# A change to a kernel

A Trainium2 kernel in raw Bass. Each change is traced through the code before it is run; then its result is given, and at the end why.

## The inputs

From the reference program:

~~~python
D_MODEL = 2048
BATCH = 1
SEQ = 256
DEPTH = 2
N_A_LAYERS = DEPTH // 2
N_B_LAYERS = DEPTH - N_A_LAYERS
RWKV_HEAD = 64
RWKV_HEADS = D_MODEL // RWKV_HEAD
D_DECAY_LORA = max(32, int(round(1.8 * D_MODEL ** 0.5 / 32)) * 32)
D_AAA_LORA = max(32, int(round(1.8 * D_MODEL ** 0.5 / 32)) * 32)
D_GATE_LORA = max(32, int(round(0.6 * D_MODEL ** 0.8 / 32)) * 32)
GN_EPS = 64e-5
MOBA_HEAD_DIM = 128
MOBA_HEADS = D_MODEL // MOBA_HEAD_DIM
MOBA_BLOCK = 256
MOBA_TOPK = 3
MOBA_Q_CHUNK = 32
NEG = -1e30
D_FF = ((8 * D_MODEL // 3 + 255) // 256) * 256
ALPHA = (2 * DEPTH) ** 0.25
BETA = (8 * DEPTH) ** -0.25
LN_EPS = 1e-5
kernel_name = "yoco_rwkv7_moba_deepnorm"
_drawn_inputs = setup_inputs
def setup_inputs(seed: int = 0) -> dict:
    key = jax.random.key(seed)
    ks = iter(jax.random.split(key, 40))
    f32 = jnp.float32
    D, F, H, N = D_MODEL, D_FF, RWKV_HEADS, RWKV_HEAD
    A, Bn = N_A_LAYERS, N_B_LAYERS
    HD = MOBA_HEADS * MOBA_HEAD_DIM
    def dense(shape, fan_in, scale=1.0):
        return jax.random.normal(next(ks), shape, f32) * (scale * fan_in ** -0.5)
    def noise(shape, s):
        return jax.random.normal(next(ks), shape, f32) * s
    ratio = jnp.arange(D, dtype=f32) / (D - 1)
    w0_base = -6.0 + 5.0 * ratio ** 0.85 + 0.5
    return {
        "x": jax.random.normal(next(ks), (BATCH, SEQ, D), f32),
        "a_mix": jax.random.uniform(next(ks), (A, 6, D), f32, 0.1, 0.9),
        "a_w_r": dense((A, D, D), D),
        "a_w_k": dense((A, D, D), D),
        "a_w_v": dense((A, D, D), D),
        "a_w_o": dense((A, D, D), D, BETA),
        "a_w0": w0_base[None, :] + noise((A, D), 0.1),
        "a_w1": dense((A, D, D_DECAY_LORA), D, 0.1),
        "a_w2": dense((A, D_DECAY_LORA, D), D_DECAY_LORA, 0.1),
        "a_a0": noise((A, D), 0.1),
        "a_a1": dense((A, D, D_AAA_LORA), D, 0.1),
        "a_a2": dense((A, D_AAA_LORA, D), D_AAA_LORA, 0.1),
        "a_g1": dense((A, D, D_GATE_LORA), D),
        "a_g2": dense((A, D_GATE_LORA, D), D_GATE_LORA),
        "a_k_k": 0.85 + noise((A, D), 0.02),
        "a_k_a": 1.0 + noise((A, D), 0.02),
        "a_r_k": -0.04 + noise((A, H, N), 0.02),
        "a_lnx_w": 1.0 + noise((A, D), 0.02),
        "a_lnx_b": noise((A, D), 0.02),
        "kv_w_k": dense((D, HD), D),
        "kv_w_v": dense((D, HD), D),
        "b_w_q": dense((Bn, D, HD), D),
        "b_w_o": dense((Bn, HD, D), HD, BETA),
        "ffn_w_gate": dense((DEPTH, D, F), D),
        "ffn_w_up": dense((DEPTH, D, F), D),
        "ffn_w_down": dense((DEPTH, F, D), F, BETA),
        "ln1_w": 1.0 + noise((DEPTH, D), 0.02),
        "ln1_b": noise((DEPTH, D), 0.02),
        "ln2_w": 1.0 + noise((DEPTH, D), 0.02),
        "ln2_b": noise((DEPTH, D), 0.02),
    }
def setup_inputs(seed=0):
    import zlib
    import numpy as np
    out = dict(_drawn_inputs(seed))
    spreads = {}
    factors = {'a_w1': 8.0,
     'a_w2': 8.0,
     'a_a0': 5.771,
     'a_a1': 8.0,
     'a_a2': 8.0,
     'a_k_k': 8.0,
     'a_k_a': 8.0,
     'a_r_k': 7.811,
     'a_lnx_w': 8.0,
     'a_lnx_b': 8.0}
    for name, (base, spread) in spreads.items():
        noise = np.random.default_rng([zlib.crc32(name.encode()), seed]).standard_normal(out[name].shape)
        drawn = base * np.exp(spread * noise) if base else spread * noise
        out[name] = __import__('jax').numpy.asarray(drawn.astype(out[name].dtype))
    for name, factor in factors.items():
        out[name] = (out[name] * factor).astype(out[name].dtype)
    return out
~~~

## The kernel

This version passes the check below. Parts that the changes do not touch are left out, as marked.

~~~python
from contextlib import ExitStack
import numpy as np
import concourse.bass as bass
from concourse import mybir
F32 = mybir.dt.float32
F32R = mybir.dt.float32r
ALU = mybir.AluOpType
ACT = mybir.ActivationFunctionType
AX = mybir.AxisListType
P = 128
D = 2048
T = 256
TT = T // P
KT = D // P
NB = 512
# ... lines 16 to 19 left out
KC = 2
RING = 4
PLAIN = 2
# ... lines 23 to 103 left out
LANDED = {PH[n][0] + RING + e: e for n in ("up0", "kvq", "up1") for e in range(PLAIN)}
# ... lines 105 to 119 left out
def trunk(nc, x, rows, rwkv_rows, lora, w, consts, ln_rows, y):
    with ExitStack() as ctx:
# ... lines 122 to 136 left out
        raw = sb("raw", [P, RING, KC, NB])
        with ExitStack() as early:
            rec2 = sb("rec2", [P, 8192], stack=early)
        whi = sb("whi", [P, RING, KC, NB], F32R)
# ... lines 141 to 218 left out
        rawf = raw[:].rearrange("p s k n -> p s (k n)").rearrange("p s (k n) -> p s k n", k=FK)
# ... lines 220 to 225 left out
        land = carve(big, 88 * KB, PLAIN, KC, NB)
# ... lines 227 to 239 left out
        raw_landed = [sem(f"raw_landed{s}") for s in range(RING)]
        hi_done, split_done, chunk_used = sem("hi_done"), sem("split_done"), sem("chunk_used")
# ... lines 242 to 283 left out
        def _(sp):
            def chunk(c, s, src):
                if not isinstance(c, int) or c >= RING:
                    sp.wait_ge(split_done, c - (RING - 1))
                sp.dma_start(raw[:, s], src.rearrange("(k p) n -> p k n", p=P)).then_inc(raw_landed[s], 16)
# ... lines 289 to 293 left out
            def stream_first(c0, m, done):
                for ch in range(CJ):
                    rows = m[ch * KC * P:(ch + 1) * KC * P, 0:NB]
                    if c0 + ch in LANDED:
                        s = ch % RING
                        sp.wait_ge(raw_landed[s], (c0 // RING + 1) * 16)
                        sp.wait_ge(chunk_used, done)
                        sp.dma_start(land[:, ch - RING], rows.rearrange("(k p) n -> p k n", p=P)).then_inc(raw_landed[s], 16)
                    else:
                        chunk(c0 + ch, ch % RING, rows)
            def stream_next(c0, m, cs):
                for ch in range(CJ):
                    rows = m[ch * KC * P:(ch + 1) * KC * P, cs]
                    if ch < PLAIN:
                        sp.wait_ge(chunk_used, c0 - CJ + ch + 1)
                        sp.wait_ge(raw_landed[ch], ((c0 + ch) // RING) * 16)
                        sp.dma_start(raw[:, ch], rows.rearrange("(k p) n -> p k n", p=P)).then_inc(raw_landed[ch], 16)
# ... lines 311 to 340 left out
            for n in range(LATE * KT // FK):
                if n == RING:
                    sp.wait_ge(chunk_used, PH["wo"][0])
# ... lines 344 to 354 left out
            for g in range(WHOLE):
                sp.wait_ge(fill_used, LATE * KT // FK - RING + g + 1)
                sp.dma_start(raw[:, g], w["o"][g * KC * P:(g + 1) * KC * P, 0:NB].rearrange("(k p) n -> p k n", p=P)).then_inc(fill_landed[g], 16)
# ... lines 358 to 386 left out
        def _(pool):
# ... lines 388 to 423 left out
            def then(k, ins):
                pstep.up(ins)
                wait_aside(k, pool_step, pstep.now())
            def naturals(g):
# ... lines 428 to 430 left out
                then(5, nc.gpsimd.tensor_tensor(Pe, Pe, Pi, ALU.mult))
# ... lines 432 to 438 left out
            def bonus(g):
# ... lines 440 to 445 left out
                then(2, nc.gpsimd.tensor_tensor(heads(KN_), heads(V_), bsum[:, :, g * 4:(g + 1) * 4].unsqueeze(3).broadcast_to([P, TT, 4, HD]), ALU.mult))
                nc.gpsimd.tensor_tensor(KN_[:, :, cs], KN_[:, :, cs], across(parb[:, g % 2]), ALU.add).then_inc(bonus_set, 1)
            def finish(g):
# ... lines 449 to 452 left out
                then(4, nc.gpsimd.tensor_tensor(yv, yv, across(parw[:, g % 2]), ALU.mult))
                then(5, nc.gpsimd.tensor_tensor(yv, yv, vv, ALU.add))
                nc.gpsimd.tensor_tensor(yv, yv, gv, ALU.mult).then_inc(zz_done, 1)
            naturals(0)
            pool.wait_ge(chunk_used, PH["wo"][0])
# ... lines 458 to 480 left out
            pool.wait_ge(chunk_used, PH["wo"][0] + RING)
# ... lines 482 to 495 left out
            load_wb(1, chunk_used, PH["kvq"][0])
# ... lines 497 to 501 left out
            pool.wait_ge(chunk_used, PH["down1"][0])
# ... lines 503 to 508 left out
        def _(pe):
            mm, tr = nc.tensor.matmul, nc.tensor.transpose
            def chunk(c, ch, parity, kt, hi, lo):
                s = (ch + (CF * parity if kt == FT else 0)) % RING
                pe.wait_ge(split_done, c + (ch + 1))
                for k2 in range(KC):
                    k = ch * KC + k2
                    for t in range(TT):
                        o, tok = ps[:, 2 * parity + t, :], slice(t * P, (t + 1) * P)
                        mm(o, hi[:, k, tok], whi[:, s, k2, :], start=(k == 0), stop=False)
                        mm(o, hi[:, k, tok], wlo[:, s, k2, :], start=False, stop=False)
                        last = mm(o, lo[:, k, tok], whi[:, s, k2, :], start=False, stop=(k == kt - 1))
                last.then_inc(chunk_used, 1)
# ... lines 522 to 525 left out
            def last_job(c, u, kt, hi, lo):
# ... lines 527 to 531 left out
                for t in range(TT):
                    tok = slice(t * P, (t + 1) * P)
                    for ch in range(per - kept, per):
                        s = (ch + (CF if kt == FT else 0)) % RING
                        wh, wl = (held_hi[ch - per + kept], held_lo[ch - per + kept]) if ch < per - RING else (whi[:, s], wlo[:, s])
# ... lines 537 to 543 left out
                        if t == 1:
                            last.then_inc(chunk_used, 1)
# ... lines 546 to 805 left out
            def out_parts(n):
                for _ in range(n):
# ... lines 808 to 811 left out
                    last = mm(ps[:, t, :], zf[:, KC * g + k2, t * P:(t + 1) * P], raw[:, g, k2, :], start=(g == 0 and k2 == 0), stop=False)
# ... lines 813 to 920 left out
            def z_chunk(e):
# ... lines 922 to 926 left out
                for k2 in range(KC):
                    k = ch * KC + k2
                    for t in range(TT):
                        o, tok, s = ps[:, 2 * b + t, :], slice(t * P, (t + 1) * P), e % RING
                        mm(o, ahi[:, k, tok], whi[:, s, k2, :], start=(b == 1 and k == 0), stop=False)
                        mm(o, ahi[:, k, tok], wlo[:, s, k2, :], start=False, stop=False)
                        last = mm(o, alo[:, k, tok], whi[:, s, k2, :], start=False, stop=(k == KT - 1))
                last.then_inc(chunk_used, 1)
# ... lines 935 to 939 left out
            def normed_job(n, name):
# ... lines 941 to 949 left out
                def plain(t, ch):
                    tok = slice(t * P, (t + 1) * P)
                    pe.wait_ge(ln_aff, (n * TT + t) * CJ + ch + 1)
                    pe.wait_ge(raw_landed[ch], (c // RING + 1) * 16)
                    for k2 in range(KC):
                        k = ch * KC + k2
                        last = mm(ps[:, t, :], hF[:, k, tok], raw[:, ch, k2, :], start=(k == 0), stop=False)
                    if t:
                        last.then_inc(chunk_used, 1)
# ... lines 959 to 961 left out
                for ch in range(PLAIN):
# ... lines 963 to 965 left out
                for ch in range(PLAIN):
                    plain(1, ch)
                for ch in range(PLAIN, CJ):
                    pe.wait_ge(ln_hi, n * CJ + ch - PLAIN + 1)
# ... lines 970 to 1041 left out
            def out_chunk(e):
# ... lines 1043 to 1047 left out
                for k2 in range(KC):
                    k = ch * KC + k2
                    for t in range(TT):
                        o, tok, s = ps[:, 2 * b + t, :], slice(t * P, (t + 1) * P), e % RING
                        mm(o, ahi[:, k, tok], whi[:, s, k2, :], start=(k == 0), stop=False)
                        mm(o, ahi[:, k, tok], wlo[:, s, k2, :], start=False, stop=False)
                        last = mm(o, alo[:, k, tok], whi[:, s, k2, :], start=False, stop=(k == KT - 1))
                last.then_inc(chunk_used, 1)
# ... lines 1056 to 1091 left out
        def _(act):
            A = nc.scalar.activation
            def split_hi(c, u, n):
                for ch in range(n):
                    s = (c + ch if isinstance(c, int) else ch) % RING
                    act.wait_ge(raw_landed[s], ((c + ch) // RING + 1 if isinstance(c, int) else u + ch // RING + 1) * 16)
                    src = raw[:, s]
                    if isinstance(c, int) and c + ch in LANDED:
                        src = land[:, LANDED[c + ch]]
                        act.wait_ge(chunk_used, c + ch - LANDED[c + ch] - RING)
                    elif not isinstance(c, int) or c + ch >= RING:
                        act.wait_ge(chunk_used, c + (ch - RING + 1))
                    nc.scalar.copy(whi[:, s], src).then_inc(hi_done, 1)
# ... lines 1105 to 1107 left out
            for g in range(KT // KC):
                act.wait_ge(xt_made, g + 1)
                nc.scalar.copy(xT[:, g * KC:(g + 1) * KC, 1:T + 1], ps[:, g % 3, :].rearrange("p (k t) -> p k t", k=KC)).then_inc(xt_copied, 1)
                if g == 0:
                    act.wait_ge(rows_made, 1)
                    nc.scalar.copy(mixT[:], ps[:, 3, 0:6 * KT]).then_inc(bank_free[0], 1)
                elif g == 3:
                    act.wait_ge(rows_made, 2)
                    nc.scalar.copy(lnT[:], ps[:, 3, 0:P]).then_inc(bank_free[1], 1)
            split_hi(0, 0, RING - 1)
            A(nsmall[:, 1:2], ident[:, 0:1], ACT.Tanh)
            def operand_hi(n, g):
                act.wait_ge(mix_done, n * (KT // KC) + g + 1)
                nc.scalar.copy(ahi[:, g * KC:(g + 1) * KC], xxT[:, g * KC:(g + 1) * KC] if n == 2 else mtmp[:, g % 2]).then_inc(mixhi_done, 1)
# ... lines 1122 to 1124 left out
            nc.scalar.copy(ha[0:LR], ps[0:LR, 5, 0:T]).then_inc(lora1_copied, 1)
# ... lines 1126 to 1135 left out
            def project(c0, n, dst, col=0):
                with act.Fori(0, n // 2) as i:
                    for b in range(2):
                        split_hi(i * (2 * CJ) + (c0 + b * CJ + RING), i * (2 * CJ // RING) + (c0 + b * CJ + RING) // RING, CJ)
                        act.wait_ge(chunk_used, i * (2 * CJ) + (c0 + (b + 1) * CJ))
                        nc.scalar.copy(dst[:, :, bass.ds(i * (2 * NB) + (col + b * NB), NB)], ps[:, 2 * b:2 * b + 2, :]).then_inc(bank_free[b], 1)
# ... lines 1142 to 1152 left out
            def evacuate(c0, b, dst):
                act.wait_ge(chunk_used, c0 + (b + 1) * CJ)
                nc.scalar.copy(dst[:, :, b * NB:(b + 1) * NB], ps[:, 2 * (b % 2):2 * (b % 2) + 2, :]).then_inc(bank_free[b % 2], 1)
# ... lines 1156 to 1183 left out
            def chunk_decays(g):
                act.wait_ge(pc_made, g + 1)
                nc.scalar.copy(PC[:, g % 3].rearrange("p l c -> p (l c)"),
                               ps[:, 2, :].rearrange("p (j c) -> p j c", c=CHUNK)[:, :, CHUNK - 1]).then_inc(pc_set, 1)
            def turned(g, a):
# ... lines 1189 to 1192 left out
                nc.scalar.copy(RI[g % 2][:, a, :, 0:2].rearrange("p j n c -> p n j c"),
# ... lines 1194 to 1196 left out
                nc.scalar.copy(BK[:, a], ps[:, 5 + 2 * a].rearrange("p (n t c) -> p n t c", n=2, t=TT)).then_inc(q["bkT_set"], 1)
            def move(dst, src):
                nc.scalar.copy(dst[half(1)], src[half(0)])
                return nc.scalar.copy(dst[half(0)], src[half(1)])
            def value_part(g, a):
# ... lines 1202 to 1205 left out
                (nc.scalar.copy(dst, src) if a else move(dst, src)).then_inc(q["av_set"], 1)
            def outer(g, l, aside=None):
                act.wait_ge(ixt_made, 5 * g + l)
                if l < 5:
                    nc.scalar.copy(XT[g % 2][:, 0], ps[:, 0, T:2 * T]).then_inc(xt_kept, 1)
# ... lines 1211 to 1214 left out
                else:
                    nc.scalar.copy(XT[g % 2][:, 0], ps[:, 0, T:2 * T])
                    nc.scalar.copy(XT[g % 2][:, 1], ps[:, 2, 0:T]).then_inc(ixt_set, 1)
            def keep(g):
                act.wait_ge(fill_used, (g - EARLY + 1) * (KT // FK))
                nc.scalar.copy(V_[:, :, g * 2 * P:(g + 1) * 2 * P], ps[:, 3, :].rearrange("p (t c) -> p t c", t=TT)).then_inc(fill_copied, 1)
# ... lines 1221 to 1226 left out
            def solutions(g, a):
# ... lines 1228 to 1230 left out
                (nc.scalar.copy(UHW[:, a], src) if a else move(UHW[:, a], src)).then_inc(q["uhw_set"], 1)
            def outputs(g):
                for a in (1, 0):
                    q = lq[a]
                    act.wait_ge(q["y_made"], g + 1)
                    nc.scalar.copy(R_[:, :, (2 * g + a) * P:(2 * g + a + 1) * P].rearrange("p t (h i) -> p h t i", h=2),
                                   ps[:, 4 + 2 * a:6 + 2 * a, 0:P].rearrange("p h (t i) -> p h t i", t=TT)).then_inc(q["y_set"], 1)
            def keep_gate(g):
                act.wait_ge(gate_made, g + 1)
                nc.scalar.copy(L_[:, :, g * 2 * P:(g + 1) * 2 * P], ps[:, 3, :].rearrange("p (t c) -> p t c", t=TT)).then_inc(gate_kept, 1)
            def keep_zt(g, bank):
                act.wait_ge(z_tr, g + 1)
                nc.scalar.copy(zf[:, KC * g:KC * (g + 1)], ps[:, bank, :].rearrange("p (k t) -> p k t", k=KC)).then_inc(zt_kept, 1)
# ... lines 1244 to 1254 left out
                if s == 7:
                    outer(s, 1, lambda: (keep_gate(3), solutions(s - 1, 0)))
                else:
                    outer(s, 1, (lambda: solutions(s - 1, 0)) if s else None)
                if s and more:
                    own_decays(s + 1)
                outer(s, 2)
                if s == 7:
                    keep_gate(4)
                    keep_gate(5)
                if s in (0, 5):
                    keep({0: 4, 5: 6}[s])
                outer(s, 3)
                if s:
                    outputs(s - 1)
                if s == 7:
                    keep_gate(6)
                if more:
                    turned(s + 1, 0)
                outer(s, 4)
                if s == 7:
                    for g, bank in ((0, 4), (1, 6), (2, 5)):
                        keep_zt(g, bank)
                if s == 2:
                    keep(5)
                if more:
                    turned(s + 1, 1)
                if s == 6:
                    keep(7)
                if s == 2:
                    keep_gate(0)
                outer(s, 5)
                if more:
                    first(s + 1)
                if s in (2, 6):
                    keep_gate({2: 1, 6: 2}[s])
                if more:
                    for a in (1, 0):
                        value_part(s + 1, a)
                if s:
                    squares(s - 1)
                if s + 2 < GROUPS:
                    decays(s + 2)
            keep_zt(3, 4)
            for a in (1, 0):
                solutions(GROUPS - 1, a)
            keep_gate(GROUPS - 1)
            outputs(GROUPS - 1)
            c = PH["wo"][0]
            def z_hi(g, src):
                k = slice(g * KC, (g + 1) * KC)
                if g >= WHOLE:
                    act.wait_ge(z_tr, g + 1)
                nc.scalar.copy(ahi[:, k], src).then_inc(zhi_done, 1)
            def z_bank(bank):
                return ps[:, bank, :].rearrange("p (k t) -> p k t", k=KC)
            z_hi(4, z_bank(2))
            z_hi(5, z_bank(3))
            split_hi(c, 0, 1)
            split_hi(c + 1, 0, 1)
            squares(GROUPS - 1)
            z_hi(6, z_bank(6))
            split_hi(c + 2, 0, 1)
            for g in range(WHOLE):
                z_hi(g, zf[:, KC * g:KC * (g + 1)])
            split_hi(c + 3, 0, 10)
            z_hi(7, z_bank(5))
            split_hi(c + 13, 0, len(ZOUT) + (NJ - 2) * CJ - 13)
            def quiet_jobs(c0, n, kt):
                per = kt // KC
                with act.Fori(0, n // 2 - 1) as i:
                    split_hi(i * (2 * per) + (c0 + RING), i * (2 * per // RING) + (c0 + RING) // RING, 2 * per)
                c = c0 + (n - 2) * per + RING
                split_hi(c, c // RING, 2 * per - RING)
            def norm_affine(n, c0):
                def affine(t):
                    for b in range(NJ):
                        act.wait_ge(ln_tr, (n * TT + t) * NJ + b + 1)
                        for k2 in range(4):
                            k = 4 * b + k2
                            ins = A(hF[:, k, t * P:(t + 1) * P], ps[:, 4 + b, k2 * P:(k2 + 1) * P], ACT.Identity,
                                    scale=lnT[:, (n * 2) * KT + k:(n * 2) * KT + k + 1],
                                    bias=lnT[:, (n * 2 + 1) * KT + k:(n * 2 + 1) * KT + k + 1])
                            if t == 0 and k % KC == 0 and k < PLAIN * KC:
                                ins.then_inc(hi_done, 1)
# ... lines 1340 to 1348 stand in the diff
                for ch in range(CHUNKS - 2 * RING, CHUNKS):
                    s, late = ch % RING, ch >= CHUNKS - RING
                    act.wait_ge(raw_landed[s], (ch // RING + 1) * 16)
                    if late:
                        act.wait_ge(chunk_used, ch - 2 * RING + 1)
                    nc.scalar.copy(whi[:, s] if late else held_hi[ch - CHUNKS + 2 * RING], raw[:, s]).then_inc(hi_done, 1)
            def ffn(layer):
                c0, _ = PH[f"up{layer}"]
                u0 = layer * FB
                def hidden_hi(i, f0):
                    act.wait_ge(h_tr, i + 1)
                    A(hThi[:, f0, :], ps[:, 4:6, :].rearrange("p a (k t) -> p (a k) t", k=2), ACT.Copy).then_inc(hhi_done, 1)
                split_hi(c0 + RING, c0 // RING + 1, CJ)
                act.wait_ge(chunk_used, c0 + CJ)
                A(gtmp, ps[:, 0:2, :], ACT.Silu).then_inc(bank_free[0], 1)
                split_hi(c0 + RING + CJ, c0 // RING + 1 + CJ // RING, CJ)
                act.wait_ge(h_done, (1 if layer == 0 else 3) * TT)
                with act.Fori(0, FB - 1) as i:
                    c = i * (2 * CJ) + (c0 + 2 * CJ)
                    u = i * (2 * CJ // RING) + (c0 + 2 * CJ) // RING
                    split_hi(c + RING, u + 1, CJ)
                    act.wait_ge(h_tr, i + (u0 + 1))
                    act.wait_ge(chunk_used, c + CJ)
                    A(gtmp, ps[:, 0:2, :], ACT.Silu).then_inc(bank_free[0], 1)
                    hidden_hi(i + u0, bass.ds(i * 4, 4))
                    split_hi(c + (RING + CJ), u + (1 + CJ // RING), CJ)
                c = PH[f"down{layer}"][0] + RING
                split_hi(c, c // RING, 1)
                hidden_hi(u0 + FB - 1, slice((FB - 1) * 4, FB * 4))
                split_hi(c + 1, c // RING, NJ * CF - RING - 1 - layer * 2 * RING)
            norm_affine(0, PH["up0"][0])
            ffn(0)
            norm_affine(1, PH["kvq"][0])
            c = PH["kvq"][0]
            split_hi(c + RING, c // RING + 1, CJ + 6)
            act.wait_ge(h_done, 2 * TT)
            for b in range(2):
                if b == 1:
                    split_hi(c + RING + CJ + 6, 0, 2)
                act.wait_ge(chunk_used, c + (b + 1) * CJ)
                nc.scalar.copy(Kn[:, :, b * NB:(b + 1) * NB], ps[:, 2 * b:2 * b + 2, :]).then_inc(bank_free[b], 1)
            project(c + 2 * CJ, 2, Kn, 2 * NB)
            project(c + NJ * CJ, NJ, Vn)
            q0 = c + 2 * NJ * CJ
            def keep_q(b):
                act.wait_ge(chunk_used, q0 + (b + 1) * CJ)
                nc.scalar.copy(Qn[:, :, b * NB:(b + 1) * NB], ps[:, 2 * (b % 2):2 * (b % 2) + 2, :]).then_inc(bank_free[b % 2], 1)
            def probs(i):
                sm, mx = Sm[i % 2], asm[i % 2]
                act.wait_ge(nm_set, i + 1)
                for h in range(2):
                    A(sm[:, h, 0:P], sm[:, h, 0:P], ACT.Exp, bias=mx[:, 0, 0, h:h + 1], scale=SCALE, accum_out=mx[:, 1, 0, h:h + 1])
                    last = A(sm[:, h, P:3 * P], sm[:, h, P:3 * P], ACT.Exp, bias=mx[:, 0, 1, h:h + 1], scale=SCALE, accum_out=mx[:, 1, 1, h:h + 1])
                last.then_inc(p_set, 1)
            def keep_pt(i):
                act.wait_ge(pt_made, i + 1)
                nc.scalar.copy(PT[i % 2], ps[:, 4:6, 0:3 * P]).then_inc(pt_set, 1)
            def keep_out(i):
                act.wait_ge(o_made, i + 1)
                if i < KEPT:
                    nc.scalar.copy(okept[:, i], ps[:, 6:8, 0:T]).then_inc(o_kept, 1)
                    return
                act.wait_ge(chunk_used, min(PH["ao"][0], PH["ao"][0] - CJ + i + 1))
                nc.scalar.copy(ahi[:, 2 * i:2 * i + 2], ps[:, 6:8, 0:T]).then_inc(ohi_set, 1)
            def hand_over(i):
                act.wait_ge(chunk_used, PH["ao"][0] - CJ + i + 1)
                nc.scalar.copy(ahi[:, 2 * i:2 * i + 2], okept[:, i]).then_inc(ohi_set, 1)
            A(nsmall[:, 0:1], rstd[:, 0:1], ACT.Exp)
            split_hi(q0 + RING, 0, CJ)
            keep_q(0)
            for p in range(STEPS):
                ahead = q0 + CJ + 4 * p + RING
                split_hi(ahead, 0, 1)
                if p == 5:
                    hand_over(0)
                split_hi(ahead + 1, 0, 1)
                if p:
                    keep_pt(p - 1)
                if p == 5:
                    hand_over(1)
# ... lines 1429 to 1449 left out
        def _(dve):
            V = nc.vector
            step = Count(dve_step)
            def then(ins):
                step.up(ins)
                dve.wait_ge(dve_step, step.now())
            def rsqrt_seed(dst, src, t):
                I32 = mybir.dt.int32
                then(V.tensor_scalar(t.bitcast(I32), src.bitcast(I32), 1, None, ALU.logical_shift_right))
                then(V.tensor_scalar(dst.bitcast(I32), t.bitcast(I32), -1.0, float(0x5F3759DF), ALU.mult, ALU.add))
            def newton(dst, src, t):
                then(V.tensor_tensor(t, dst, dst, ALU.mult))
                then(V.scalar_tensor_tensor(out=t, in0=t, scalar=-0.5, in1=src, op0=ALU.mult, op1=ALU.mult))
                then(V.scalar_tensor_tensor(out=dst, in0=t, scalar=1.5, in1=dst, op0=ALU.add, op1=ALU.mult))
# ... lines 1464 to 1467 left out
            def split_lo(c, n, s0=0):
                for ch in range(n):
                    s = (s0 + ch) % RING
                    dve.wait_ge(hi_done, c + (ch + 1))
                    src = land[:, LANDED[c + ch]] if isinstance(c, int) and c + ch in LANDED else raw[:, s]
                    V.tensor_tensor(wlo[:, s], src, whi[:, s].bitcast(F32), ALU.subtract).then_inc(split_done, 1)
            V.memset(warm, 0.0).then_inc(warm_set, 1)
            then(V.memset(xT[:, :, 0:1], 0.0))
# ... lines 1476 to 1493 left out
            def mix(n, m, g):
                if n:
                    dve.wait_ge(chunk_used, n * NJ * CJ - CJ + g + 1)
# ... lines 1497 to 1506 left out
            def normalise(n, part):
# ... lines 1508 to 1521 left out
                elif part == 1:
# ... lines 1523 to 1525 left out
                    then(last)
                    then(V.tensor_scalar(nr[0], nr[0], 1e-24, None, ALU.max))
                    rsqrt(nr[1], nr[0], nr[2])
                    then(V.tensor_scalar(nr[1], nr[1], -1.0, None, ALU.mult))
                elif part == 2:
                    then(V.scalar_tensor_tensor(out=ntmp, in0=b_, scalar=1.0, in1=k_a, op0=ALU.subtract, op1=ALU.mult))
                    then(V.scalar_tensor_tensor(out=k_, in0=ntmp, scalar=1.0, in1=k_, op0=ALU.add, op1=ALU.mult))
                else:
                    then(by_head(kn, nr[1], ALU.mult))
                    then(V.scalar_tensor_tensor(out=b_, in0=kn, scalar=-1.0, in1=b_, op0=ALU.mult, op1=ALU.mult))
            def bonus(n):
# ... lines 1537 to 1539 left out
                then(V.tensor_tensor(ntmp, K_[:, :, cs], bcast_row(rk), ALU.mult))
                then(V.tensor_tensor(ntmp, ntmp, R_[:, :, cs], ALU.mult))
# ... lines 1542 to 1578 left out
            def blank(g):
# ... lines 1580 to 1582 left out
                then(last)
# ... lines 1584 to 1586 left out
                then(last)
# ... lines 1588 to 1595 left out
            def first_block(g, a):
                q = lq[a]
                dve.wait_ge(q["g_set"], g + 1)
                ins = V.tensor_tensor(XT[g % 2][:, a].rearrange("p (h t c) -> p h t c", h=2, t=TT),
# ... lines 1600 to 1627 left out
            def group_norm(i, part):
# ... lines 1629 to 1634 left out
                if part == 0:
                    for q in lq:
                        dve.wait_ge(q["y_set"], i + 1)
                    then(V.tensor_reduce(gsm[:, 0].rearrange("p (t h) -> p t h", t=TT), heads(yv), AX.X, ALU.add))
                    then(V.tensor_scalar(gsm[:, 1], gsm[:, 0], 1.0 / HD, None, ALU.mult))
                elif part == 1:
                    V.tensor_tensor(heads(yv), heads(yv), per_head(gsm[:, 1]), ALU.subtract).then_inc(y_centred, 1)
                elif part == 2:
                    dve.wait_ge(y_squared, i + 1)
                    then(V.tensor_reduce(gsm[:, 0].rearrange("p (t h) -> p t h", t=TT), heads(y_sq), AX.X, ALU.add))
                    then(V.tensor_scalar(gsm[:, 2], gsm[:, 0], 1.0 / HD, GN_EPS, ALU.mult, ALU.add))
# ... lines 1646 to 1653 left out
            dve.wait_ge(chunk_used, PH["wo"][0])
# ... lines 1655 to 1712 left out
            def finish(g):
# ... lines 1714 to 1716 left out
                then(V.tensor_tensor(yv, yv, bcast_row(parw[:, g % 2]), ALU.mult))
                then(V.tensor_tensor(yv, yv, vv, ALU.add))
# ... lines 1719 to 1723 left out
            group_norm(GROUPS - 1, 0)
            group_norm(GROUPS - 1, 1)
            split_lo(c + 1, 1, 1)
            z_lo(6, z_bank(6))
            split_lo(c + 2, 1, 2)
            for g in range(WHOLE):
                z_lo(g, zf[:, KC * g:KC * (g + 1)])
            for n in range(2, 6):
                split_lo(c + n + 1, 1, (n + 1) % RING)
                group_norm(GROUPS - 1, n)
            dve.wait_ge(y_normed, GROUPS)
            split_lo(c + 7, 1, 7 % RING)
            finish(GROUPS - 1)
            split_lo(c + 8, 5)
            z_lo(7, z_bank(5))
            def residual(c0, kt, n):
                per = kt // KC
                done = [c0 + (b + 1) * per for b in range(NJ)]
                if n in (0, 2):
                    order = (ZOUT, OUT)[n // 2]
                    done = [c0 + 1 + max(e for e, (b, _) in enumerate(order) if b == 0)] + [c0 + len(order) + m * per for m in range(3)]
                at = c0 + RING + {0: 9, 1: 1, 2: 2 * CJ - RING, 3: 1}[n]
                ends = [n + RING for n in done[:3]] + done[3:]
                if n in (0, 2):
                    ends[0] -= 1
                for b in range(NJ):
                    for ch in range(at, ends[b]):
                        s = ch % RING
                        e = ch - CHUNKS + 2 * RING
                        wh, wl = (held_hi[e], held_lo[e]) if 0 <= e < RING else (whi[:, s], wlo[:, s])
                        dve.wait_ge(hi_done, ch + 1)
                        V.tensor_tensor(wl, raw[:, s], wh.bitcast(F32), ALU.subtract).then_inc(split_done, 1)
                    at = ends[b]
                    if b == NJ - 1:
                        break
                    dve.wait_ge(chunk_used, done[b])
                    if b == 0 and n == 0:
                        dve.wait_ge(h0_in, 16)
                    cs = slice(b * NB, (b + 1) * NB)
                    V.scalar_tensor_tensor(out=Zn[:, :, cs], in0=H[:, :, cs], scalar=ALPHA, in1=ps[:, 2 * (b % 2):2 * (b % 2) + 2, :],
                                           op0=ALU.mult, op1=ALU.add).then_inc(bank_free[b % 2], 1)
                    dve.wait_ge(bank_free[b % 2], (c_jobs[n] + b) // 2 + 2)
                    for t in range(TT):
                        V.bn_stats(stats[:, t, b, :], Zn[:, t, cs])
            def last_block(c0, kt, n, t):
                c_next = c0 + NJ * kt // KC - (WHOLE if n == 0 else 0)
                cs = slice((NJ - 1) * NB, NJ * NB)
                if t == 0:
                    dve.wait_ge(tile_done, n + 1)
                else:
                    dve.wait_ge(chunk_used, c_next)
                ins = V.scalar_tensor_tensor(out=Zn[:, t, cs], in0=H[:, t, cs], scalar=ALPHA, in1=ps[:, 2 + t, :], op0=ALU.mult, op1=ALU.add)
                if t == 0 and c_next == CHUNKS:
                    then(ins)
                elif t == 0:
                    ins.then_inc(split_done, 1)
                    dve.wait_ge(split_done, c_next + 1)
                else:
                    ins.then_inc(bank_free[1], 1)
                    dve.wait_ge(bank_free[1], (c_jobs[n] + NJ - 1) // 2 + 2)
                ins = V.bn_stats(stats[:, t, NJ - 1, :], Zn[:, t, cs])
                if c_next < CHUNKS and t:
                    ins.then_inc(split_done, 1)
                    dve.wait_ge(split_done, c_next + PLAIN)
                else:
                    then(ins)
                then(V.bn_aggr(mv[:, t, :], stats[:, t]))
                V.tensor_scalar(var[:, t:t + 1], mv[:, t, 1:2], LN_EPS, None, ALU.add).then_inc(var_set, 1)
            def centred(n, t, b):
                if b == 0:
                    dve.wait_ge(root_set, n * TT + t + 1)
                cs = slice(b * NB, (b + 1) * NB)
                V.tensor_scalar(Zn[:, t, cs], Zn[:, t, cs], mv[:, t, 0:1], rstd[:, t:t + 1], ALU.subtract, ALU.mult).then_inc(xhat_done, 1)
            def split_act(n, g):
                dve.wait_ge(ln_aff, (n * TT + 1) * CJ + g + 1)
                k = slice(g * KC, (g + 1) * KC)
                then(V.tensor_copy(ahi[:, k], hF[:, k]))
                V.tensor_tensor(alo[:, k], hF[:, k], ahi[:, k].bitcast(F32), ALU.subtract).then_inc(ln_hi, 1)
            def norm(n, c_prev, kt, c0):
                for t in range(TT):
# ... lines 1804 to 1813 stand in the diff
                for g in range(RING, CJ):
                    split_act(n, g)
                    split_lo(c0 + g, 1, g % RING)
                dve.wait_ge(chunk_used, c0 + PLAIN)
                for g in range(PLAIN):
                    split_act(n, g)
            c_jobs = [PH["wo"][1], PH["down0"][1], PH["ao"][1], PH["down1"][1]]
            def natural(n, t, j):
                if j == 0:
                    dve.wait_ge(wb_in, (n + 1) * 16)
                    then(V.tensor_tensor(H[:, t], Zn[:, t], wb[:, 0], ALU.mult))
                else:
                    V.tensor_tensor(H[:, t], H[:, t], wb[:, 1], ALU.add).then_inc(h_done, 1)
            def natural_and_split(n, c0):
                c = c0 + CJ
                for t in range(TT):
                    for j in range(2):
                        split_lo(c, 2, c % RING)
                        natural(n, t, j)
                        c += 2
                split_lo(c, c0 + RING + 2 * CJ - c, c % RING)
            def ffn(layer):
                c0, j0 = PH[f"up{layer}"]
                u0 = layer * FB
                def multiply(c_end, up_seen):
                    dve.wait_ge(bank_free[0], up_seen)
                    dve.wait_ge(chunk_used, c_end)
                    V.tensor_tensor(gtmp, gtmp, ps[:, 2:4, :], ALU.mult).then_inc(bank_free[1], 1)
                def hidden_lo(i, f0):
                    dve.wait_ge(hhi_done, i + 1)
                    V.tensor_tensor(hTlo[:, f0, :], ps[:, 4:6, :].rearrange("p a (k t) -> p (a k) t", k=2),
                                    hThi[:, f0, :].bitcast(F32), ALU.subtract).then_inc(hlo_done, 1)
                natural_and_split(2 * layer, c0)
                with dve.Fori(0, FB - 1) as i:
                    c = i * (2 * CJ) + (c0 + 2 * CJ)
                    multiply(c, i + (j0 // 2 + 2))
                    split_lo(c + RING, CJ)
                    hidden_lo(i + u0, bass.ds(i * 4, 4))
                    split_lo(c + (RING + CJ), CJ)
                multiply(c0 + FB * 2 * CJ, j0 // 2 + FB + 1)
                split_lo(PH[f"down{layer}"][0] + RING, 1)
                hidden_lo(u0 + FB - 1, slice((FB - 1) * 4, FB * 4))
            residual(PH["wo"][0], KT, 0)
            norm(0, PH["wo"][0], KT, PH["up0"][0])
            ffn(0)
            residual(PH["down0"][0], FT, 1)
            norm(1, PH["down0"][0], FT, PH["kvq"][0])
            natural_and_split(1, PH["kvq"][0])
            quiet(PH["kvq"][0] + 2 * CJ, 6)
            q0 = PH["kvq"][0] + 2 * NJ * CJ
            def ahead(at):
                split_lo(q0 + at + RING, 1, at % RING)
            def keep_qkt(i):
                dve.wait_ge(qk_tr, i + 1)
                if i >= 2:
                    dve.wait_ge(s_made, i - 1)
                V.tensor_copy(QKT[i % 2], ps[:, 4:6, :]).then_inc(qkt_set, 1)
            def maxima(i):
                sm, mx = Sm[i % 2], asm[i % 2][:, 0]
                dve.wait_ge(s_made, i + 1)
                if i >= 2:
                    dve.wait_ge(pt_made, i - 1)
                V.tensor_tensor(sm, ps[:, 6:8, 0:3 * P], cap.unsqueeze(1).broadcast_to([P, 2, 3 * P]), ALU.min).then_inc(s_read, 1)
                dve.wait_ge(s_read, i + 1)
                V.tensor_reduce(mx[:, 0], sm[:, :, 0:P], AX.X, ALU.max)
                then(V.tensor_reduce(mx[:, 1], sm[:, :, P:3 * P], AX.X, ALU.max))
                V.tensor_scalar(mx, mx, NEG / SCALE, -SCALE, ALU.max, ALU.mult).then_inc(nm_set, 1)
            def norm_probs(i):
                sm, rs = Sm[i % 2], asm[i % 2][:, 2]
                dve.wait_ge(p_set, i + 1)
                then(V.reciprocal(rs, asm[i % 2][:, 1]))
                V.tensor_tensor(sm[:, :, 0:P], sm[:, :, 0:P], rs[:, 0].unsqueeze(2).broadcast_to([P, 2, P]), ALU.mult)
                V.tensor_tensor(sm[:, :, P:3 * P], sm[:, :, P:3 * P], rs[:, 1].unsqueeze(2).broadcast_to([P, 2, 2 * P]),
                                ALU.mult).then_inc(p_normed, 1)
            def out_lo(i):
                dve.wait_ge(ohi_set, i + 1)
                V.tensor_tensor(alo[:, 2 * i:2 * i + 2], okept[:, i] if i < KEPT else ps[:, 6:8, 0:T],
                                ahi[:, 2 * i:2 * i + 2].bitcast(F32), ALU.subtract).then_inc(olo_set, 1)
            split_lo(q0 + RING, CJ)
            dve.wait_ge(cap_in, 16)
# ... lines 1894 to 1957 left out
~~~

## The check

Each version is built for the chip and then run in the instruction-level simulator with its race detector on. The run must end, and the outputs must be finite and agree with the reference within bounds. A version can fail by a data race, a semaphore race, a deadlock, NaN or inf, wrong values, a read of memory that it has not written, or a refusal by the build. The simulator fills memory that was never written with NaN and refuses most reads of bytes that still belong to an earlier tile.

## Change 1, to the kernel above

~~~diff
--- before.py
+++ after.py
@@ -1340,9 +1340,6 @@
                             if k % KC == KC - 1:
                                 ins.then_inc(ln_aff, 1)
                 affine(0)
-                act.wait_ge(raw_landed[PLAIN], (c0 // RING + 1) * 16)
-                act.wait_ge(chunk_used, c0 + PLAIN - RING + 1)
-                nc.scalar.copy(whi[:, PLAIN], raw[:, PLAIN]).then_inc(hi_done, 1)
                 affine(1)
             def held_out():
                 act.wait_ge(bank_free[0], (PH["down1"][1] + NJ - 2) // 2 + 2)
@@ -1804,10 +1801,13 @@
                     last_block(c_prev, kt, n, t)
                     for b in range(NJ):
                         centred(n, t, b)
+                dve.wait_ge(hi_done, c0 + PLAIN)
+                for ch in range(PLAIN, RING):
+                    dve.wait_ge(raw_landed[ch], (c0 // RING + 1) * 16)
+                    dve.wait_ge(chunk_used, c0 + ch - RING + 1)
+                    V.tensor_copy(whi[:, ch], raw[:, ch]).then_inc(hi_done, 1)
+                dve.wait_ge(hi_done, c0 + RING)
                 split_lo(c0 + PLAIN, 1, PLAIN)
-                dve.wait_ge(raw_landed[RING - 1], (c0 // RING + 1) * 16)
-                dve.wait_ge(chunk_used, c0)
-                V.tensor_copy(whi[:, RING - 1], raw[:, RING - 1]).then_inc(hi_done, 1)
                 split_act(n, PLAIN)
                 split_lo(c0 + RING - 1, 1, RING - 1)
                 split_act(n, RING - 1)
~~~

### Trace

1. Hunks in diff order.
   - ACT `norm_affine`: three lines between `affine(0)` and `affine(1)` go. They were the waits on `raw_landed[PLAIN]` and `chunk_used`, and the copy `raw[:, 2]` to `whi[:, 2]` with its `hi_done` increment.
   - DVE `norm`, added: a wait `hi_done >= c0 + PLAIN`, a loop over slots 2 and 3 that copies raw to whi with one `hi_done` increment each, then a wait `hi_done >= c0 + RING`, before `split_lo(c0 + PLAIN, 1, PLAIN)`.
   - DVE `norm`, removed: the old slot 3 copy and its two waits after the first `split_lo`.

2. Removed ACT block. Its increment was the third after c0, and it moves to DVE, so the total per phase stays 2 (affine) + 2 = RING. Its waits move with it: for ch=2 `raw_landed[2]` at `(c0 // RING + 1) * 16` and `chunk_used >= c0 - 1`, for ch=3 `raw_landed[3]` and `chunk_used >= c0`. `last_block` at t=1 has already waited `chunk_used` for `c_next`, which is the c0 of the next phase, so neither chunk_used wait can block. The count closes, but ACT no longer orders its later increments behind the slot 2 copy.

3. Operands. `V.tensor_copy(whi[:, ch], raw[:, ch])` is SBUF to SBUF, F32 into F32R, exactly the form of the removed slot 3 copy. The old readers of whi slots 2 and 3 are PE matmuls counted by `chunk_used`, and DVE's own subtractions, whose `split_done` PE waited for before those matmuls, so overwriting is covered by the waits of step 2. Legal and no WAR.

4. First new wait, `hi_done >= c0 + PLAIN`. Which increments meet it? In `affine(0)`, `t == 0 and k % KC == 0 and k < PLAIN * KC` holds for k=0 and k=2: two increments, c0+1 and c0+2. ACT's next `hi_done` increment comes after these on the same strict FIFO engine, and DVE's own come after the wait. This wait has one meaning. Can it hang? `affine(0)` needs `ln_tr` from t=0, fed by `centred(n, 0, b)`, which DVE issued earlier. It closes without a cycle.

5. Second new wait, `hi_done >= c0 + RING`. It is meant to mean affine's 2 plus DVE's 2. Can another increment reach it first? After `affine(1)`, ACT runs `split_hi(c0 + RING, c0 // RING + 1, CJ)` in `ffn(0)`, and with `CJ + 6` for kvq.
   - ch=0: chunk c0+4, s=0, LANDED value 0. It waits `raw_landed[0]` for the land DMA and `chunk_used >= c0 + 4 - 0 - 4 = c0`, then `nc.scalar.copy(whi[:, s], src).then_inc(hi_done, 1)`.
   - ch=1: chunk c0+5, LANDED value 1, `chunk_used >= c0 + 5 - 1 - 4 = c0`, another increment.
   - ch=2: `chunk_used >= c0 + 3`, so it must wait for PE.
   So ACT can give two increments with nothing from DVE's copies.

6. Is ACT ordered behind those copies some other way? `affine(1)` waits `ln_tr` for t=1, which follows `centred(n, 1, b)`; those instructions precede both copies on DVE. The land DMA waits an earlier `raw_landed[0]` and `chunk_used` at `done`; the callers that give `done` are left out. PE's `plain` waits `ln_aff` and `raw_landed[ch]`, never whi slots 2 or 3, so even `chunk_used` at c0+1 or c0+2 would not depend on the copies. Nothing printed orders them.

7. Values: affine gives c0+2. If ACT adds chunks c0+4 and c0+5, the count is c0+4 = c0+RING with neither DVE copy finished; with one each, only slot 2 is finished. The wait can be met by different increments. `split_lo(c0 + 2, 1, 2)` then waits `hi_done >= c0 + 3`, already true, and reads `whi[:, 2]`. The Trainium skill, on VectorE, says the drain does not make a same-engine read after write safe and that a semaphore is needed, so the data is exposed as well.

8. Did the earlier form have this fault? There the first `split_lo` waited for c0+3, and ACT's slot 2 copy was necessarily the third ACT increment. DVE's slot 3 copy came next, and `split_act(n, PLAIN)` with `then(V.tensor_copy(ahi...))` waited on a later DVE instruction before slot 3 was subtracted. By the wait for c0+4, affine, slot 2 and slot 3 had all been counted. In the new form nothing waits on `dve_step` between the copies and the second wait, so the earlier argument does not carry over.

9. Remaining places. `split_act` and the later `split_lo(c0 + g)` for g from 4 to 7 are unchanged; the latter need c0+5 and more. Slot 3's subtraction still follows `split_act`, so its data is safer than slot 2's. No shape or space changes.

10. Forecast: the ambiguous `hi_done >= c0 + RING` wait comes first, in up0, with the unordered read of `whi[:, 2]` as its consequence. In practice ACT's 16 activations of `affine(1)` probably let DVE win, so wrong values are unlikely; a detector that judges order rather than timing should report a semaphore race.

Verdict before the run: it fails with a semaphore race (chance of passing: 17 in 100).

### Result

The version failed with a semaphore race.

~~~text
SemaphoreRace: Activation (I-13048) increments semaphore 104:hi_done from 112 to 113 and is not ordered after DVE (I-15917)'s wait for it >= 112, which can be met by DVE (I-15912) (incremented it to 111), DVE (I-15915) (incremented it to 112) and also by DVE (I-15912) (incremented it to 111) and this update: on hardware the wait may pass after either.
~~~

## Trying a fix

Steps 5 to 7 found this fault. With c0 = 108, I-15917 is the wait for c0 + RING, I-15912 and I-15915 are the DVE copies, and I-13048 is the next ACT increment. The copies need a completion guarantee independent of hi_done; split_act's dve_step wait, placed before split_lo, supplies it.

~~~diff
--- before.py
+++ after.py
@@ -1807,7 +1807,6 @@
                     dve.wait_ge(chunk_used, c0 + ch - RING + 1)
                     V.tensor_copy(whi[:, ch], raw[:, ch]).then_inc(hi_done, 1)
-                dve.wait_ge(hi_done, c0 + RING)
+                split_act(n, PLAIN)
                 split_lo(c0 + PLAIN, 1, PLAIN)
-                split_act(n, PLAIN)
                 split_lo(c0 + RING - 1, 1, RING - 1)
                 split_act(n, RING - 1)
~~~

The wait inside split_act covers a later DVE instruction, so both copies and their increments are complete before either split_lo; affine's two were awaited earlier. The count c0 + RING is then settled whatever ACT adds, as for slot 3 before the change. The risk is that ln_hi now precedes the slot 2 split_done. The loop from RING already has that order, so PE likely waits for both. No count or space changes. Chance of passing: 86 in 100.

The patched version passed the check.

The run confirms that the reordered lines pass the check; the patched version was not run on a chip. The patch cures the fault: the early wait for c0 + RING is gone, and the `dve_step` wait inside `split_act` completes both copies before either subtraction. It gives up the overlap of slot 2's subtraction with the first part of `affine(1)`, since `split_act(n, PLAIN)` first waits for `ln_aff`. Both copies stay on DVE. That PE waits for both `ln_hi` and `split_done` rests partly on left-out lines.

## Why change 1 failed

The deciding rule is the message's: a wait must not be meetable by different sets of increments. Before the change, ACT's own slot 2 copy came ahead of its landed chunks, and the `dve_step` wait in `split_act` settled slot 3's copy before the wait for c0+4. After it, ACT's next increment is ordered neither after the new wait nor after slot 3's copy, which that wait is meant to count.

The ambiguous count is real on a chip; harm is unclear. In the message's combination slot 2 is finished, and slot 3 is read after `split_act` has waited on `dve_step`. Two early ACT increments would leave slot 2's copy unconfirmed, but slot 3's copy lies between, and the Trainium skill's VectorE page measured that one intervening DVE op removes the stale read.

The trace in hindsight. Steps 5 and 6 decided it. The message shows step 7's one-each case; the case of two ACT increments is not named there. Step 7 goes further than its source in "so the data is exposed as well": the VectorE page it cites lists one intervening DVE op among the remedies, and slot 3's copy lies between slot 2's copy and its subtraction. Step 10 repeats this as "the unordered read of `whi[:, 2]`". Step 8 correctly names what protected the old form, and the patched version puts the same protection in front of both subtractions. Step 6 rested on left-out callers of `done`; the message settles that no order came from there.

To carry over. When increments of one counting semaphore move from one engine to another, check whether the first engine's next increments can now reach the same threshold without the moved ones. A private step semaphore can confirm same-engine copies before the shared count is used.
